# A change to a kernel

A Trainium2 kernel in Tile. Each change is traced through the code before it is run; then its result is given, and at the end why.

## The inputs

From the reference program:

~~~python
D_MODEL = 1024
BATCH = 1
SEQ = 256
DEPTH = 4
N_MIXERS = 3
D_FF = 2816
EPS = 1e-6
GDN_HEADS = 8
GDN_DK = 128
GDN_DV = 128
GDN_CONV = 4
GDN_CHUNK = 64
SC_WIDTH = 3
NSA_HEADS = 16
NSA_KV_HEADS = 4
NSA_GROUP = NSA_HEADS // NSA_KV_HEADS
NSA_DH = 64
CMP_BLOCK = 32
CMP_STRIDE = 16
CMP_HIDDEN = 256
SLC_BLOCK = 64
SLC_TOPK = 16
N_LOCAL = 2
WINDOW = 512
NSA_Q_BLOCK = 32
ROPE_THETA = 10000.0
NEG = -1e30
FORCE = 1e9
N_GDN = (DEPTH + 2) // 3
N_SC = (DEPTH + 1) // 3
N_NSA = DEPTH // 3
kernel_name = "hybrid_gdn_shortconv_nsa_macaron"
~~~

The reference program's inputs, by name, type and shape:

~~~text
x: float32 [1, 256, 1024]
positions: int32 [1, 256]
ffn_norm: float32 [4, 2, 1024]
ffn_w_gate_up: float32 [4, 2, 1024, 5632]
ffn_w_down: float32 [4, 2, 2816, 1024]
mixer_norm: float32 [4, 1024]
gdn_w_in: float32 [2, 1024, 4112]
gdn_conv_w: float32 [2, 4, 3072]
gdn_A_log: float32 [2, 8]
gdn_dt_bias: float32 [2, 8]
gdn_out_norm: float32 [2, 128]
gdn_w_out: float32 [2, 1024, 1024]
sc_w_in: float32 [1, 1024, 3072]
sc_conv_w: float32 [1, 3, 1024]
sc_w_out: float32 [1, 1024, 1024]
nsa_w_in: float32 [1, 1024, 2608]
nsa_q_norm: float32 [1, 64]
nsa_k_norm: float32 [1, 3, 64]
nsa_cmp_pe: float32 [1, 2, 32, 64]
nsa_cmp_w1: float32 [1, 2, 2048, 256]
nsa_cmp_b1: float32 [1, 2, 256]
nsa_cmp_w2: float32 [1, 2, 256, 64]
nsa_cmp_b2: float32 [1, 2, 64]
nsa_w_out: float32 [1, 1024, 1024]
~~~

## The kernel

This version passes the check below. Parts that the changes do not touch are left out, as marked.

~~~python
from contextlib import ExitStack
import concourse.bass as bass
import concourse.tile as tile
from concourse import mybir
from concourse._compat import with_exitstack
F32 = mybir.dt.float32
F32R = mybir.dt.float32r
BF16 = mybir.dt.bfloat16
I32 = mybir.dt.int32
AF = mybir.ActivationFunctionType
OP = mybir.AluOpType
AX = mybir.AxisListType
D = 1024
S = 256
DFF = 2816
KT = D // 128
# ... lines 17 to 23 left out
class Weights:
    ROOM, LOADS = 6, 4
    def __init__(self, tc, ctx):
        self.nc = tc.nc
        self.raw_pool = ctx.enter_context(tc.tile_pool(name="raw", bufs=self.LOADS))
        self.part_pool = ctx.enter_context(tc.tile_pool(name="parts", bufs=self.ROOM))
        self.srcs, self.halves, self.last, self.kept = [], [], {}, set()
        self.raw, self.parts = {}, {}
        self.loaded = self.high = self.low = self.retired = self.freed = 0
    def add(self, srcs, halves):
        first, piece = len(self.srcs), len(self.halves) // 2
        self.srcs += srcs
        for n, view in halves:
            self.last[first + n] = len(self.halves)
            self.halves.append((first + n, view))
        return list(range(piece, len(self.halves) // 2))
    def keep(self, srcs):
        first = len(self.srcs)
        self.srcs += srcs
        self.kept.update(range(first, len(self.srcs)))
        return list(range(first, len(self.srcs)))
# ... lines 45 to 50 left out
    def free(self):
        while self.freed < self.loaded and self.freed not in self.kept and self.last[self.freed] < self.low:
# ... lines 53 to 61 left out
    def load(self):
        while self.loaded < min(self.freed + self.LOADS, len(self.srcs)):
            src = self.srcs[self.loaded]
            raw = self.view(self.raw_pool.tile([128, 2048], F32, name="raw"), src.shape[1:])
# ... lines 66 to 75 left out
    def hi(self):
# ... lines 77 to 79 left out
        raw = self.half(g)
        self.parts[g] = [self.view(self.part_pool.tile([128, 1024], F32R, name=x), raw.shape[1:])
                         for x in ("whi", "wlo")]
        self.nc.scalar.activation(self.parts[g][0], raw, AF.Copy)
# ... lines 84 to 91 left out
    def ahead(self, i):
        while self.high < min(2 * i + 2, len(self.halves), self.retired + self.ROOM):
# ... lines 94 to 98 left out
        while self.low < self.high:
# ... lines 100 to 110 left out
def kernel_body(ctx, tc, plan, a, out):
    nc = tc.nc
    ctx.enter_context(tc.manual_schedule())
    const = ctx.enter_context(tc.tile_pool(name="const", bufs=1))
    big = ctx.enter_context(tc.tile_pool(name="big", bufs=1))
    work = ctx.enter_context(tc.tile_pool(name="work", bufs=2))
    psum = ctx.enter_context(tc.tile_pool(name="psum", bufs=1, space=bass.MemoryType.PSUM))
    W = Weights(tc, ctx)
    def bank(tag="acc"):
        return psum.tile([128, 512], F32, name=tag, tag=tag, bufs=4)
    def mid():
        return bank("mid")
    def b8(dt, name, shape=(KT, S)):
        return big.tile([128, *shape], dt, name=name, tag="b8", bufs=10)
    def t2(name, shape=(2, S), dt=F32):
        return work.tile([128, *shape], dt, name=name, tag="t2", bufs=8)
# ... lines 127 to 138 left out
        return ids
    def add_cols(w, c0, n):
        w = w.rearrange("(k p) n -> p k n", p=128)
        ids = []
        for c in range(c0, c0 + n, 512):
            ids += W.add([w[:, h:h + 4, c:c + 512] for h in (0, 4)],
                         [(h, lambda r, s=s: r[:, :, s * 256:(s + 1) * 256]) for s in range(2) for h in range(2)])
        return ids
    def add_wide(w, c):
        w = w.rearrange("(k p) n -> p k n", p=128)
        return W.add([w[:, h:h + 4, c:c + 512] for h in (0, 4)],
                     [(h, lambda r, s=s: r[:, 2 * s:2 * s + 2]) for h in range(2) for s in range(2)])
    steps = []
    for kind, layer, i in plan:
        if kind == "ffn":
            steps.append((add_pairs(a["ffn_w_gate_up"][layer, i]), add_rows(a["ffn_w_down"][layer, i], DFF)))
        if kind == "gdn":
            w = a["gdn_w_in"][i]
            steps.append((add_pairs(w[:, :2 * D]), add_pairs(w[:, 2 * D:4 * D]), add_rows(a["gdn_w_out"][i], D)))
        if kind == "nsa":
# ... lines 159 to 165 stand in the diff
            steps.append((add_pairs(w[:, D:]), add_cols(w, 0, D), add_rows(a["sc_w_out"][i], D)))
    W.load()
    ij = const.tile([128, 128], I32, name="ij")
    nc.gpsimd.iota(ij, pattern=[[1, 128]], base=0, channel_multiplier=-1)
    ident = const.tile([128, 128], F32, name="ident")
    nc.vector.tensor_scalar(ident, ij, 0.0, None, op0=OP.is_equal)
    ones = const.tile([128, 128], F32, name="ones")
    nc.vector.memset(ones, 1.0)
    neghalf = const.tile([128, 16], F32, name="neghalf")
    nc.vector.memset(neghalf, -0.5)
    x = const.tile([128, KT, S], F32, name="x")
    xin = b8(F32, "xin", (2, D))
    nc.scalar.dma_start(xin, a["x"][0].rearrange("(t p) d -> p t d", p=128))
    norm_rows = t2("norm_rows", (128,))[:96]
    nc.scalar.dma_start(norm_rows[:64], a["ffn_norm"].rearrange("l i (k p) -> (l i k) p", p=128))
    nc.scalar.dma_start(norm_rows[64:], a["mixer_norm"].rearrange("l (k p) -> (l k) p", p=128))
    p = bank()
    nc.tensor.transpose(p[:, :96], norm_rows, ident[:96, :96])
    norms = const.tile([128, 96], F32, name="norms")
    nc.vector.tensor_copy(norms, p[:, :96])
    for k in range(0, KT, 2):
        p = bank().rearrange("p (k t) -> p k t", k=2)
        for kk in range(2):
            for t in range(2):
                nc.tensor.transpose(p[:, kk, t * 128:(t + 1) * 128],
                                    xin[:, t, (k + kk) * 128:(k + kk + 1) * 128], ident)
# ... lines 192 to 194 left out
    def norm_start():
        n = Normed()
        n.hi, n.lo = b8(F32R, "xhi"), b8(F32R, "xlo")
        n.sq = b8(F32, "sq")
        return n
    def norm_hi(n, k, col):
        for kk in (k, k + 1):
            nc.scalar.activation(n.hi[:, kk], x[:, kk], AF.Copy, scale=norms[:, col + kk:col + kk + 1])
# ... lines 203 to 210 left out
    def norm_sums(n):
# ... lines 212 to 214 left out
        n.r = work.tile([128, 2], F32, name="rcol")
        nc.vector.tensor_scalar(n.r, p[:, :2], 1.0 / D, EPS, op0=OP.mult, op1=OP.add)
        nc.gpsimd.tensor_tensor(n.r, n.r, neghalf[:, :2], op=OP.pow)
    def norm_rows(n):
        dg = t2("dg", (2, 128))
        for t in range(2):
            nc.vector.tensor_scalar(dg[:, t], ident, n.r[:, t:t + 1], None, op0=OP.mult)
# ... lines 222 to 224 left out
        n.rb = work.tile([128, S], F32, name="rb")
        nc.vector.tensor_copy(n.rb, p)
    def mm3(o, w, x, first, last):
        nc.tensor.matmul(o, w[0], x[0], start=first, stop=False, skip_group_check=True)
        nc.tensor.matmul(o, w[0], x[1], start=False, stop=False, skip_group_check=True)
        nc.tensor.matmul(o, w[1], x[0], start=False, stop=last, skip_group_check=True)
    def pair(tag="acc"):
        return bank(tag).rearrange("p (s t) -> p s t", s=2)
    def rest(steps):
        while True:
# ... lines 235 to 238 left out
    def add_rows_steps(pieces, inputs, ktiles, scale, next_col):
        outs = [pair("mid") for _ in range(4)]
        nn = None
        for q, j in enumerate(pieces):
            last = q == len(pieces) - 1
# ... lines 244 to 246 left out
            for kk, m in ([(kk, m) for m in range(0, KT, 2) for kk in range(2)] if last else
# ... lines 248 to 250 left out
                for s in range(2):
                    sl = slice((m + s) * 128, (m + s + 1) * 128)
                    mm3(outs[m // 2][:, s], (hi[:, sl], lo[:, sl]), inputs(k), k == 0 and s == 0, k == ktiles - 1)
                if last and kk == 1:
                    nc.vector.scalar_tensor_tensor(x[:, m:m + 2], outs[m // 2], scale, x[:, m:m + 2],
# ... lines 256 to 270 left out
    def two_cols(j, acc, ks, n):
        for k in ks:
# ... lines 273 to 275 left out
            for s in range(2):
                mm3(acc[:, s], (hi[:, s], lo[:, s]), (n.hi[:, k], n.lo[:, k]), k == 0 and s == 0, k == KT - 1)
    def dense(j, n, between=None):
        acc = pair()
        W.use(j)
        two_cols(j, acc, range(4), n)
        if between:
            between()
        two_cols(j, acc, range(4, KT), n)
        W.retire(j)
        return acc
    def two_first(pieces, n):
        accs = [dense(pieces[0], n), pair()]
        W.use(pieces[1])
        for k in range(KT):
# ... lines 291 to 294 left out
            if k == 4:
                norm_rows(n)
                W.ahead(pieces[0] + 3)
            two_cols(pieces[1], accs[1], [k], n)
        W.retire(pieces[1])
        W.ahead(pieces[1] + 3)
        return accs
    def ffn(pieces, n, next_col, loads):
        gu, dn = pieces
        hh, hl = [], []
        def tail(m, acc):
# ... lines 306 to 308 left out
            nc.vector.tensor_mul(t, acc[:, 0], n.rb)
# ... lines 310 to 315 left out
            nc.vector.tensor_mul(h, acc[:, 1], sr)
            if m % 8 == 0:
                hh.append(b8(F32R, "hhi"))
                hl.append(b8(F32R, "hlo"))
            hi, lo = hh[m // 8][:, m % 8], hl[m // 8][:, m % 8]
            nc.scalar.activation(hi, h, AF.Copy)
            W.lo()
            nc.vector.tensor_sub(lo, h, hi)
        accs = two_first(gu, n)
        for m in range(2):
            tail(m, accs[m])
        for m in range(2, FT):
            acc = dense(gu[m], n)
            tail(m, acc)
# ... lines 330 to 333 left out
    def sc_consts():
# ... lines 335 to 337 left out
        nc.tensor.transpose(p[:, :24], sc_rows, ident[:24, :24])
        nc.vector.tensor_copy(sc_taps, p[:, :24])
    def sc(pieces, n, next_col):
        cx, bs, outs = pieces
        sc_consts()
        y = b8(F32, "sc_y")
        zh, zl = b8(F32R, "sc_zh"), b8(F32R, "sc_zl")
        def tail(m, acc, rb2):
# ... lines 346 to 348 left out
            nc.vector.tensor_mul(t, acc[:, 0], rb2)
            nc.vector.tensor_mul(c, acc[:, 1], t)
            W.lo()
            yc = t2("t_y")[:, 0]
            nc.scalar.activation(yc, c, AF.Copy, scale=sc_taps[:, 16 + m:17 + m])
# ... lines 354 to 359 left out
        accs = two_first(cx, n)
        rb2 = work.tile([128, S], F32, name="rb2", bufs=1)
        nc.vector.tensor_mul(rb2, n.rb, n.rb)
        for m in range(2):
            tail(m, accs[m], rb2)
        for m in range(2, KT):
            tail(m, dense(cx[m], n), rb2)
        for m in range(0, KT, 2):
            acc = dense(bs[m // 2], n)
            W.hi()
            z = t2("t_z")
            nc.vector.tensor_mul(z, acc, y[:, m:m + 2])
            W.hi()
            nc.scalar.activation(zh[:, m:m + 2], z, AF.Copy)
# ... lines 374 to 376 left out
        return add_rows_out(outs, lambda k: (zh[:, k], zl[:, k]), KT, 1.0, next_col)
# ... lines 378 to 380 left out
    dram = ctx.enter_context(tc.tile_pool(name="dram", bufs=1, space=bass.MemoryType.DRAM))
    def small(name, shape, dt=F32):
        return work.tile([128, *shape], dt, name=name, bufs=1)
    def gdn_masks():
# ... lines 385 to 413 left out
        if not hasattr(G, "identb"):
            G.identb = const.tile([128, 128], BF16, name="identb")
            nc.vector.tensor_copy(G.identb, ident)
# ... lines 417 to 419 left out
    def gdn_loads(g, i):
# ... lines 421 to 428 left out
        on = small("onorm", (1,))
# ... lines 430 to 434 left out
        p = mid()
        nc.tensor.transpose(p[:, :96], rows, ident[:96, :96])
# ... lines 437 to 439 left out
        nc.scalar.activation(g.ab[0], wab, AF.Copy)
        nc.vector.tensor_sub(g.ab[1], wab, g.ab[0])
        g.on = small("onhalf", (1,))
        nc.vector.tensor_scalar(g.on, on, 0.5, None, op0=OP.mult)
    def gdn_decays(g, n):
        p = mid()[:16, :S]
# ... lines 446 to 448 left out
        nc.scalar.activation(c, p, AF.Copy)
        yield
        p = mid()[:, :32].rearrange("p (t c) -> p t c", t=2)
        for t in range(2):
            nc.tensor.transpose(p[:, t], c[:, t * 128:(t + 1) * 128], ident[:16, :16])
# ... lines 454 to 482 left out
        nc.gpsimd.tensor_mul(g.g, q, eA[:, None, :].to_broadcast([128, 2, 8]))
        yield
        p = mid()[:, :32].rearrange("p (x t h) -> p x t h", x=2, t=2)
# ... lines 486 to 500 left out
    def tiles(j, n, engine=None):
        acc = pair()
        W.use(j)
        for k in range(KT):
            if k:
                yield
            two_cols(j, acc, [k], n)
            converted(k, engine)
        W.retire(j)
        return [acc]
    class Dense:
        def __init__(self, work):
            self.tails, self.done = [], 0
            self.steps, self.finished = self.run(work), False
        def run(self, work):
            for products, tail in work:
                acc = yield from products
                self.tails.append(tail(acc))
# ... lines 519 to 522 left out
        def fill(self, steps):
            for _ in range(steps):
                next(self.steps, None)
                self.done += 1
                self.pump()
        def until(self, step):
            self.fill(max(0, step - self.done))
        def meet(self, condition):
            while not condition():
                self.fill(1)
            print("met", self.done)
        def products(self):
            for _ in self.steps:
                self.done += 1
                self.pump()
    def l2(name, shape=(2, S), dt=F32):
        return work.tile([128, *shape], dt, name=name, tag="l2", bufs=5)
# ... lines 540 to 542 left out
    def conv_silu(t, taps, tiles, o):
        for s, m in enumerate(tiles):
            nc.scalar.activation(o[:, s], t[:, s], AF.Copy, scale=taps[:, 72 + m:73 + m])
        yield from wait(2)
# ... lines 547 to 551 left out
        yield from wait(4)
        nc.scalar.activation(t, o, AF.Tanh, scale=0.5)
        yield from wait(2)
        nc.vector.scalar_tensor_tensor(o, t, 1.0, o, op0=OP.add, op1=OP.mult)
    def four(tag="mid"):
        return bank(tag).rearrange("p (x c) -> p x c", x=4)
    def gdn(pieces, n, next_col, g):
        qk, vg, outs = pieces
# ... lines 560 to 562 left out
        for half in range(2):
            h = Gdn()
            h.ready, h.values = False, 0
            h.ga = b8(F32, "ga", (4, 2, 2, 128))
            k = b8(F32, "gk", (4, 4, 128))
            h.kE, h.kd, h.qd, h.g0 = (k[:, q] for q in range(4))
            H.append(h)
        def scaled(acc):
            while not hasattr(n, "rb"):
                yield
            t = t2("g_t")
            nc.vector.tensor_mul(t, acc, n.rb[:, None, :].to_broadcast([128, 2, S]))
            yield
            return t
        def head_in(h, acc):
            t = yield from scaled(acc)
            o = l2("g_qk")
            yield from conv_silu(t, g.taps, (h, 8 + h), o)
            yield from wait(3)
            QK[h] = o
        def head_mid(h):
            x, f = QK[h], H[h // 4]
            e = h % 4
            pk = mid().rearrange("p (t s c) -> p t s c", t=2, s=2)
            for t in range(2):
                for s in range(2):
                    nc.tensor.transpose(pk[:, t, s], x[:, s, t * 128:(t + 1) * 128], ident)
            pg = mid()[:, :256].rearrange("p (t c) -> p t c", t=2)
            for t in range(2):
                nc.tensor.matmul(pg[:, t], g.g[:, t, h:h + 1].to_broadcast([128, 128]), G.tri,
                                 start=t == 0, stop=False, skip_group_check=True)
            pa = mid().rearrange("p (t s c) -> p t s c", t=2, s=2)
            for t in range(2):
                c = slice(t * 128, (t + 1) * 128)
# ... lines 597 to 603 left out
            nc.scalar.activation(f.kd[:, e], pk[:, 0, 1], AF.Copy, scale=g.ekd[:, h:h + 1])
            nc.scalar.activation(f.kE[:, e], pk[:, 1, 1], AF.Copy, scale=g.egc[:, h:h + 1])
            nc.gpsimd.tensor_mul(f.qd[:, e], x[:, 0, 128:], eb)
            yield
            nc.tensor.matmul(pg, G.identb, G.neg, start=False, stop=True, skip_group_check=True)
# ... lines 609 to 611 left out
            nc.vector.tensor_mul(f.ga[:, e], pa, dm[:, :, None, :].to_broadcast([128, 2, 2, 128]))
            yield
        def vg_in(m, acc):
            h, e = H[m // 4], m % 4
            t = yield from scaled(acc)
            th, o = t2("g_th", (S,)), t2("g_v", (1, S))
            nc.scalar.activation(th, t[:, 1], AF.Tanh, scale=0.5)
            nc.vector.scalar_tensor_tensor(h.gates[e // 2][:, e % 2], th, 1.0, t[:, 1], op0=OP.add, op1=OP.mult)
            yield from conv_silu(t[:, :1], g.taps, (16 + m,), o)
            yield from wait(3)
            p = bank()[:, :256].rearrange("p (t c) -> p t c", t=2)
            for t in range(2):
                nc.tensor.transpose(p[:, t], o[:, 0, t * 128:(t + 1) * 128], ident)
            yield
            for t in range(2):
                nc.scalar.activation(h.v[:, 2 * e + t], p[:, t], AF.Copy, scale=h.sv[:, 2 * e + t:2 * e + t + 1])
            h.values += 1
        def lanes(q):
            h = H[q]
            i = b8(F32, "gi", (2, 8, 128))
            h.iv, h.ivt = i[:, 0], i[:, 1]
            w = b8(F32, "gv", (16, 128))
            h.v, h.S, h.u0 = w[:, :8], w[:, 8:12], None
            h.gates = [h.g0.rearrange("p (s t) c -> p s (t c)", s=2),
# ... lines 636 to 645 left out
            nc.vector.tensor_mul(h.B, h.B, nD[:, :, None].to_broadcast([128, 8, 128]))
            db = dram.tile([4, 8, 32, 32], F32, name="db", bufs=2)
            di = dram.tile([4, 8, 32, 32], F32, name="di", bufs=2)
            for b in range(4):
                r = slice(32 * b, 32 * b + 32)
# ... lines 651 to 657 left out
            V, T = X[:, 0], X[:, 1].rearrange("p e c -> p (e c)")
            nc.gpsimd.tensor_copy(V, G.eye32)
            yield from wait(3)
# ... lines 661 to 664 left out
            yield from wait(6)
            M = M.rearrange("p x (y c) -> p (x y) c", c=32)
            for k in range(31):
                e, c = k // 4 + 1, 31 - k
                t = T[:, :e * c].rearrange("p (e c) -> p e c", c=c)
                nc.gpsimd.tensor_mul(t, M[:, k:k + 1, k + 1:].to_broadcast([128, e, c]),
                                     V[:, :e, k:k + 1].to_broadcast([128, e, c]))
# ... lines 672 to 676 left out
            yield from wait(4)
            for b in range(4):
                r = slice(32 * b, 32 * b + 32)
                nc.sync.dma_start(h.iv[r, :, r], di[b].rearrange("h e c -> e h c"))
            yield from wait(16 if q == 0 else 10)
            h.ready = True
        def merges(q, tag):
# ... lines 684 to 686 left out
            for x in range(2):
                p = four(tag)
                for y in range(4):
                    nc.tensor.transpose(p[:, y], iv[x][:, y], ident)
                nc.scalar.activation(ivt[x], p, AF.Copy)
            yield
            for mask, last in ((G.m1, False), (G.m2, True)):
                pt = []
                for x in range(2):
                    p = four(tag)
# ... lines 697 to 699 left out
                    nc.vector.tensor_mul(pt[x], p, mask[:, None, :].to_broadcast([128, 4, 128]))
                yield
                for x in range(2):
                    p = four(tag)
                    for y in range(4):
                        nc.tensor.matmul(p[:, y], pt[x][:, y], iv[x][:, y], start=True, stop=True)
                    if not last:
                        p2 = four(tag)
# ... lines 708 to 712 left out
        def scan(q, tag):
# ... lines 714 to 717 left out
            def every(f):
                p = four(tag)
# ... lines 720 to 723 left out
            nc.vector.tensor_mul(v[:, :, 0], p, D[:, :, 0, None].to_broadcast([128, 4, 128]))
            p = every(lambda e, o: nc.tensor.matmul(o, h.kE[:, e], iv[:, 2 * e + 1], start=True, stop=True))
            nc.scalar.activation(wT, p, AF.Copy, scale=-1.0)
            yield
            p = every(lambda e, o: nc.tensor.matmul(o, h.kd[:, e], v[:, e, 0], start=True, stop=True))
            nc.scalar.activation(h.S, p, AF.Copy)
# ... lines 730 to 735 left out
            nc.vector.tensor_mul(v[:, :, 1], p, D[:, :, 1, None].to_broadcast([128, 4, 128]))
# ... lines 737 to 743 left out
        def finish(q, t, tag):
# ... lines 745 to 753 left out
            for e in range(4):
                nc.scalar.activation(o[:, e], h.o[t][:, e], AF.Copy, scale=rf[:, e:e + 1])
            yield
            p = four(tag)
            for e in range(4):
                nc.tensor.transpose(p[:, e], o[:, e], ident)
            c = slice(t * 128, (t + 1) * 128)
            for m in range(2):
                og = o[:, 2 * m:2 * m + 2]
                nc.vector.scalar_tensor_tensor(og, p[:, 2 * m:2 * m + 2], g.on, h.gates[m][:, :, c],
                                               op0=OP.mult, op1=OP.mult)
            if not z:
                z.extend((b8(F32R, "gzh"), b8(F32R, "gzl")))
            zh, zl = (y[:, 4 * q:4 * q + 4, c] for y in z)
            nc.scalar.activation(zh, o, AF.Copy)
            nc.vector.tensor_sub(zl, o, zh)
            yield
        dense = Dense([(tiles(qk[h], n, nc.gpsimd if h > 1 else None), lambda acc, h=h: head_in(h, acc[0])) for h in range(8)]
                      + [(tiles(vg[m], n), lambda acc, m=m: vg_in(m, acc[0])) for m in range(8)])
        dense.fill(10)
        norm_sums(n)
        dense.fill(2)
# ... lines 776 to 778 left out
        dense.fill(2)
        for _, steps in zip(decays, (2, 11, 2)):
            dense.fill(steps)
        for h in range(8):
            dense.meet(lambda: h in QK)
            for _, steps in zip(head_mid(h), (3, 3)):
                dense.fill(steps)
            if h % 4 == 3:
                dense.tails.append(lanes(h // 4))
                dense.pump()
        def during(chain, steps):
            for _ in chain:
                dense.fill(steps)
        dense.meet(lambda: H[0].ready)
        during(merges(0, "mid"), 2)
        dense.meet(lambda: H[0].values == 4)
# ... lines 795 to 800 left out
        during(outputs(0, "mid"), 2)
        dense.products()
        rows = add_rows_steps(outs, lambda k: (z[0][:, k], z[1][:, k]), KT, 1.0, next_col)
# ... lines 804 to 808 left out
        while not (H[1].ready and H[1].values == 4):
            dense.pump()
            filled(1)
        for chain, steps in ((merges(1, "acc"), 1), (outputs(1, "acc"), 1)):
# ... lines 813 to 817 left out
    def nsa_loads(g, i):
# ... lines 819 to 836 left out
        nc.scalar.activation(g.wg[0], w, AF.Copy)
        nc.vector.tensor_sub(g.wg[1], w, g.wg[0])
        p = mid()
        nc.tensor.transpose(p[:, :32], rows[:32, 0], ident[:32, :32])
        nc.tensor.transpose(p[:, 32:36], rows[:4, 1], ident[:4, :4])
        g.pe = small("npe", (36,))
        nc.vector.tensor_copy(g.pe, p[:, :36])
        if not hasattr(G, "identb"):
            G.identb = const.tile([128, 128], BF16, name="identb")
            nc.vector.tensor_copy(G.identb, ident)
# ... lines 847 to 850 left out
        g.cneg = small("ncneg", (2, 16))
        nc.vector.tensor_scalar(g.cneg, im, 0.0, -1e30, op0=OP.is_lt, op1=OP.mult)
        g.any = small("nany", (2,))
        nc.vector.tensor_scalar(g.any, im[:, :, 0], 0.0, None, op0=OP.is_ge)
# ... lines 855 to 857 left out
        T = l2("nang", (8, 32 * 2))
# ... lines 859 to 861 left out
        ang, n, v, sn, cs = (T[:, q].rearrange("p (t f) -> p t f", t=2) for q in range(1, 6))
# ... lines 863 to 870 left out
        nc.vector.scalar_tensor_tensor(cs, v, -1.0, v, op0=OP.mult, op1=OP.max)
        nc.vector.tensor_scalar(cs, cs, -1.0, PI / 2, op0=OP.mult, op1=OP.add)
        nc.scalar.activation(sn, v, AF.Sin)
        nc.scalar.activation(cs, cs, AF.Sin)
        yield
        c = b8(F32, "nsa_c", (1792,))
        g.rope = c[:, :768].rearrange("p (q x t d) -> p q x t d", q=3, x=2, t=2)
        g.vc = c[:, 768:1792].rearrange("p (g x d) -> p g x d", g=4, x=4)
        for q, w in ((0, 0), (1, 2), (2, 3)):
            for h in range(2):
                own, other = (g.rows[:, w, None, 32 * x:32 * x + 32].to_broadcast([128, 2, 32]) for x in (h, 1 - h))
                f = slice(32 * h, 32 * h + 32)
                nc.vector.tensor_mul(g.rope[:, q, 0, :, f], cs, own)
                nc.vector.scalar_tensor_tensor(g.rope[:, q, 1, :, f], sn, 2.0 * h - 1.0, other,
                                               op0=OP.mult, op1=OP.mult)
        nc.vector.tensor_mul(g.rows[:, 1], g.rows[:, 1], g.rows[:, 0])
        nc.gpsimd.memset(g.vc, 0.0)
    def wide(js, n, engine=None):
        accs = [bank(), bank()]
        for q, j in enumerate(js):
            W.use(j)
            for kk in range(4):
                k = 4 * q + kk
                wh, wl = W.part(j, kk)
                for t in range(2):
                    if k or t:
                        yield
                    xh, xl = (v[:, k, t * 128:(t + 1) * 128] for v in (n.hi, n.lo))
                    nc.tensor.matmul(accs[t], xh, wh, start=k == 0, stop=False)
                    nc.tensor.matmul(accs[t], xh, wl, start=False, stop=False)
                    nc.tensor.matmul(accs[t], xl, wh, start=False, stop=k == KT - 1)
                    converted(2 * kk + t, engine)
# ... lines 903 to 909 stand in the diff
        def gate_products():
            p = bank()[:48, :S]
            for k in range(KT):
                if k:
                    yield
                mm3(p, [v[:, k] for v in g.wg], (n.hi[:, k], n.lo[:, k]), k == 0, k == KT - 1)
            return p
        def gates_in(acc):
            c = t2("gate_rows", (S,))[:48]
            nc.scalar.activation(c, acc, AF.Copy)
            rh = small("nrh", (2,))
            nc.vector.tensor_scalar(rh, n.r, 0.5, None, op0=OP.mult)
            yield from wait(2)
            p = mid()[:, :96].rearrange("p (t c) -> p t c", t=2)
            for t in range(2):
                nc.tensor.transpose(p[:, t], c[:, t * 128:(t + 1) * 128], ident[:48, :48])
            yield
            for t in range(2):
                nc.scalar.activation(gates[:, t], p[:, t].rearrange("p (h x) -> p h x", x=3), AF.Tanh,
# ... lines 929 to 934 stand in the diff
            while not hasattr(n, "rb"):
                yield
            ev = t2("ev")
            nc.vector.tensor_mul(ev, acc, n.rb[:, None, :].to_broadcast([128, 2, S]))
            yield from wait(2)
            nc.gpsimd.dma_start(kv2[:64, s, 1::2], ev[64:])
            nc.gpsimd.dma_start(kv2[64:, s, 0::2, :S - 1], ev[:64, :, 1:])
            nc.scalar.activation(kv2[:64, s, 0::2], ev[:64], AF.Copy)
            nc.scalar.activation(kv2[64:, s, 1::2, :S - 1], ev[64:, :, 1:], AF.Copy)
            yield from wait(8 if s == 0 else 10)
            while s and "blk" not in ready:
                yield
            for h in range(2):
                src = kv2[:, s, :, 16 * h:16 * h + 240].rearrange("p g (c m l) -> p g c m l", c=15, l=2)[..., 0]
                pe = g.pe[:, None, 16 * s + 8 * h:16 * s + 8 * h + 8].to_broadcast([128, 15, 8])
                for q in range(4):
                    nc.vector.tensor_add(blk[h][:, :, q].rearrange("p m c -> p c m"), src[:, q], pe)
                yield
            ready.add(("blk", s))
        def compress(s, ws):
            while ("blk", s) not in ready:
                yield
            ph = mid()[:, :128].rearrange("p (x c) -> p x c", x=2)
# ... lines 958 to 966 stand in the diff
                W.release(ws[h])
            ready.add("blk")
            return ph
        hk = small("nhk", (2, 60))
        kc2 = small("nkc2", (4, 2, 16))
        def compressed(s, ph):
            z = t2("cz", (4, 2, 60))
            v, u, w = z[:, 0], z[:, 1], z[:, 2]
            for x in range(2):
                nc.vector.tensor_scalar(v[:, x], ph[:, x, :60], g.pe[:, 32 + 2 * s + x:33 + 2 * s + x], None, op0=OP.add)
            nc.vector.tensor_mul(u, v, v)
            nc.vector.tensor_scalar(u, u, 0.044715, 1.0, op0=OP.mult, op1=OP.add)
            nc.vector.tensor_mul(u, u, v)
            yield
            nc.scalar.activation(w, u, AF.Tanh, scale=GELU)
            yield from wait(2)
            if s == 0:
                nc.vector.scalar_tensor_tensor(hk, w, 1.0, v, op0=OP.add, op1=OP.mult)
                yield from wait(2)
                p = mid()
# ... lines 987 to 997 left out
                yield from wait(2)
                nc.vector.scalar_tensor_tensor(kc[:, 1], kc[:, 0], ms, g.rows[:60, 1], op0=OP.mult, op1=OP.mult)
                nc.vector.tensor_copy(kc[:, 0], kc[:, 1])
                nc.vector.memset(kc2, 0.0)
                yield from wait(2)
                p = mid()
                nc.tensor.transpose(p[:, :60], kc, ident[:60, :60])
                yield
                for x in range(2):
                    r = slice(64 * x, 64 * x + 64)
                    nc.vector.tensor_copy(kc2[r, :, x, :15], p[r, :60].rearrange("p (g c) -> p g c", c=15))
            else:
                nc.vector.scalar_tensor_tensor(w, w, 1.0, v, op0=OP.add, op1=OP.mult)
                hv = []
                for x in range(2):
# ... lines 1013 to 1015 left out
                    nc.vector.tensor_copy(hv[x][..., :15], h.to_broadcast([128, 4, 4, 15]))
                yield from wait(2)
                p = mid()[:, :256].rearrange("p (g d) -> p g d", g=4)
# ... lines 1019 to 1023 left out
                for x in range(4):
                    r = slice(32 * x, 32 * x + 32)
                    nc.vector.scalar_tensor_tensor(g.vc[r, :, x], p[r], 0.5,
                                                   g.rows[r, 5, None, :].to_broadcast([32, 4, 64]),
                                                   op0=OP.mult, op1=OP.add)
            ready.add(("compressed", s))
        kv = b8(F32, "kv", (2, 2, 512))
        kr = small("nkr", (2, 2, 4))
        kT = [b8(F32R, x, (2, 4, S)) for x in ("kTh", "kTl")]
        def root(r, t, scale):
# ... lines 1034 to 1036 left out
            yield from wait(3)
            nc.vector.tensor_scalar(r, r, n.r[:, t:t + 1], scale, op0=OP.mult, op1=OP.mult)
        def rotate(src, cos, sin, shape):
            c, b = t2("rot_c", shape[1:]), t2("rot_s", shape[1:])
            nc.vector.tensor_mul(c, src, cos.to_broadcast(shape))
            half = [*shape[:-1], 32]
            for h in range(2):
                f, o = slice(32 * h, 32 * h + 32), slice(32 - 32 * h, 64 - 32 * h)
                nc.vector.tensor_mul(b[..., f], src[..., o], sin[..., f].to_broadcast(half))
            return c, b
        def twice(x):
            return x[:, :, None, :].to_broadcast([128, 4, 2, 64])
        def branch_in(br, accs):
            for t in range(2):
                nc.scalar.activation(kv[:, t, br, :256], accs[t][:, :256], AF.Copy)
                nc.scalar.activation(kv[:, t, br, 256:], accs[t][:, 256:], AF.Copy, scale=n.r[:, t:t + 1])
                sq = t2("ksq", (4, 64))
                nc.scalar.activation(sq, accs[t][:, :256].rearrange("p (g d) -> p g d", d=64), AF.Square)
                yield from wait(2)
                nc.vector.tensor_reduce(kr[:, t, br], sq, axis=AX.X, op=OP.add)
                yield
            while br == 0:
                if ("kr", 1) in ready:
                    return
                yield
            for t in range(2):
                yield from root(kr[:, t], t, 1.0)
# ... lines 1064 to 1066 left out
                for b in range(2):
                    d = t2("kdup", (4, 2, 64))
                    nc.vector.tensor_mul(d, twice(y[:, b]),
                                         kr[:, t, b, :, None, None].to_broadcast([128, 4, 2, 64]))
                    yield from wait(2)
                    p = four()
                    for h in range(4):
                        nc.tensor.transpose(p[:, h], d[:, h], ident)
                    yield
                    c = slice(t * 128, (t + 1) * 128)
                    nc.scalar.activation(kT[0][:, b, :, c], p, AF.Copy)
                    yield
                    nc.vector.tensor_sub(kT[1][:, b, :, c], p, kT[0][:, b, :, c])
            ready.add(("kr", 1))
        Q = {}
        def queries_in(b, accs):
            f = Q[b] = Gdn()
            f.qr = b8(F32R, "qr", (8, S))
            qs = b8(F32, "qs", (2048,))
            f.qs = qs[:, :1024].rearrange("p (g t) -> p g t", t=S)
            f.pc = qs[:, 1024:1536].rearrange("p (t g c) -> p t g c", t=2, g=2)
            for t in range(2):
                c = slice(t * 128, (t + 1) * 128)
                x = accs[t].rearrange("p (h d) -> p h d", d=64)
                sq = t2("qsq", (8, 64))
                nc.scalar.activation(sq, x, AF.Square)
                yield
                r = work.tile([128, 8], F32, name="nqr")
                nc.vector.tensor_reduce(r, sq, axis=AX.X, op=OP.add)
                yield from root(r, t, 0.125)
                q = t2("qs", (8, 64))
                nc.vector.tensor_mul(q, x, r[:, :, None].to_broadcast([128, 8, 64]))
                y, sn = rotate(q, g.rope[:, 0, 0, t, None, :], g.rope[:, 0, 1, t, None, :], [128, 8, 64])
                yield from wait(2)
                p = four()
                for h in range(4):
                    nc.tensor.transpose(p[:, h], q[:, 2 * h:2 * h + 2], ident)
                yield
                nc.scalar.activation(f.qs[:, :, c], p, AF.Copy)
                nc.vector.tensor_add(y, y, sn)
                d = [t2("qd", (4, 2, 64), F32R) for _ in range(2)]
                for m in range(2):
                    ym = y[:, 4 * m:4 * m + 4]
                    nc.scalar.activation(d[m][:, :, 0], ym, AF.Copy)
                    nc.vector.tensor_sub(d[m][:, :, 1], ym, d[m][:, :, 0])
                yield from wait(3)
                for m in range(2):
                    p = four()
                    for h in range(4):
                        nc.tensor.transpose(p[:, h], d[m][:, h].bitcast(F32), ident)
                    yield
                    nc.scalar.activation(f.qr[:, 4 * m:4 * m + 4, c], p, AF.Copy)
# ... lines 1119 to 1170 stand in the diff
        zero = small("zero", (1,), BF16)
        nc.vector.memset(zero, 0.0)
        tag = "mid"
        def scores(h, t, x):
            nk = 128 * (t + 1)
            p = pair(tag)
            q = Q[h // 2].qr[:, 4 * (h % 2) + x, t * 128:(t + 1) * 128]
            nc.tensor.matmul(p[:, :, :nk], q, kT[0][:, :, h, :nk], start=True, stop=False, skip_group_check=True)
            nc.tensor.matmul(p[:, :, :nk], q, kT[1][:, :, h, :nk], start=False, stop=False, skip_group_check=True)
            nc.tensor.matmul(p[:, :, nk - 128:nk], G.identb, g.neg[:, None, :].to_broadcast([128, 2, 128]),
                             start=False, stop=True, skip_group_check=True)
            nm, sm = work.tile([128, 2], F32, name="nnm", bufs=4), work.tile([128, 2], F32, name="nsm", bufs=4)
            nc.vector.tensor_reduce(nm, p[:, :, :nk], axis=AX.X, op=OP.max, negate=True)
            e = P[h, t, x] = t2("np")
            for b in range(2):
                nc.scalar.activation(e[:, b, :nk], p[:, b, :nk], AF.Exp, bias=nm[:, b:b + 1],
                                     accum_out=sm[:, b:b + 1])
            yield
            nc.vector.reciprocal(sm, sm)
            nc.vector.tensor_mul(sm, sm, gates[:, t, 4 * h + x, 1:])
            for b in range(2):
                nc.vector.tensor_scalar(e[:, b, :nk], e[:, b, :nk], sm[:, b:b + 1], None, op0=OP.mult)
        def turned(h, t, x):
            e = P.pop((h, t, x))
            pt = bank(tag).rearrange("p (b k c) -> p b k c", b=2, k=2)
            for b in range(2):
                for k in range(t + 1):
                    nc.tensor.transpose(pt[:, b, k], e[:, b, k * 128:(k + 1) * 128], ident)
            o = PT[h, t, x] = t2("npt", (2, 2, 128))
            if x % 2:
                nc.vector.tensor_copy(o[:, :, :t + 1], pt[:, :, :t + 1])
            else:
                nc.scalar.activation(o[:, :, :t + 1], pt[:, :, :t + 1], AF.Copy)
        def values(h, t, x):
            if (t, x) == (0, 0):
                PO[h] = pair()
                nc.tensor.matmul(PO[h], G.identb, zero[:, :1, None].to_broadcast([128, 2, S]), start=True, stop=False,
                                 skip_group_check=True)
            c = slice(t * 128, (t + 1) * 128)
            o = PO[h][64 * (x % 2):64 * (x % 2) + 64, x // 2, c]
            pt = PT.pop((h, t, x))
            for b in range(2):
# ... lines 1213 to 1230 stand in the diff
                dense.meet(lambda: ("queries", 1) in ready)
# ... lines 1232 to 1239 stand in the diff
            if 1 <= q <= len(items):
                next(running.pop(0), None)
            if 2 <= q < len(items) + 2:
# ... lines 1243 to 1251 stand in the diff
    cols = []
    for kind, layer, i in plan:
        cols.append((layer * 2 + i) * 8 if kind == "ffn" else 64 + layer * 8)
    cols.append(None)
    n = norm_start()
    for k in range(0, KT, 2):
        norm_hi(n, k, cols[0])
        norm_lo(n, k, cols[0])
    norm_squares(n)
    W.ahead(2)
    def loads_of(kind, i):
        return gdn_loads(g, i) if kind == "gdn" else nsa_loads(g, i) if kind == "nsa" else iter(())
    g = Gdn()
    rest(loads_of(plan[0][0], plan[0][2]))
    for q, (kind, layer, i) in enumerate(plan):
        if kind == "ffn":
            then = (plan[q + 1:q + 2] or plan[:1])[0]
            n = ffn(steps[q], n, cols[q + 1], loads_of(then[0], then[2]))
        if kind == "gdn":
            n = gdn(steps[q], n, cols[q + 1], g)
# ... lines 1272 to 1275 left out
    for t in range(2):
        for h in range(2):
            p = bank()
            for k in range(4):
                nc.tensor.transpose(p[:, k * 128:(k + 1) * 128], x[:, 4 * h + k, t * 128:(t + 1) * 128], ident)
# ... lines 1281 to 1293 left out
def build(inputs, plan=PLAN):
# ... lines 1295 to 1297 left out
    from concourse import mybir as _mybir
# ... lines 1299 to 1305 left out
    outs = [nc.dram_tensor(f"out_{i}_dram", shape, _mybir.dt.from_np(_np.dtype(dtype)),
                           kind="ExternalOutput").ap() for i, (shape, dtype) in enumerate(_OUTS)]
    with _tile.TileContext(nc) as tc:
        kernel_body(tc, plan, args, outs[0])
    return nc, arrays
def kernel(**inputs):
    from concourse.bass_utils import run_bass_kernel_spmd as _run
# ... lines 1313 to 1315 left out
~~~

## The check

Each version is built for the chip and then run in the instruction-level simulator with its race detector on. The run must end, and the outputs must be finite and agree with the reference within bounds. A version can fail by a data race, a semaphore race, a deadlock, NaN or inf, wrong values, a read of memory that it has not written, or a refusal by the build. The simulator fills memory that was never written with NaN and refuses most reads of bytes that still belong to an earlier tile. Tile gives a tile its slot at its first write; tiles of one tag take their slots in the order in which the code first writes them, while other ready work may be reordered; a deadlock over slots is found when the kernel is built.

## Change 1, to the kernel above

~~~diff
--- before.py
+++ after.py
@@ -159,7 +159,7 @@
             w = a["nsa_w_in"][i]
             w1 = a["nsa_cmp_w1"][i].rearrange("s (h m p) n -> s h p m n", h=2, p=128)
             steps.append((add_wide(w, 1536), add_wide(w, 2048), add_wide(w, 0), add_cols(w, 1024, 512),
-                          W.keep([w1[0, 0], w1[0, 1]]), add_wide(w, 512), W.keep([w1[1, 0], w1[1, 1]]),
+                          add_wide(w, 512), W.keep([w1[0, 0], w1[0, 1]]), W.keep([w1[1, 0], w1[1, 1]]),
                           add_rows(a["nsa_w_out"][i], D)))
         if kind == "sc":
             w = a["sc_w_in"][i]
@@ -903,7 +903,7 @@
             W.retire(j)
         return accs
     def nsa(pieces, n, next_col, g):
-        sel, win, q0, cc, w1k, q1, w1v, outs = pieces
+        sel, win, q0, cc, q1, w1k, w1v, outs = pieces
         ready = set()
         gates = small("ngates", (2, 16, 3))
         r2 = small("nr2", (2,))
@@ -929,6 +929,7 @@
                                      scale=rh[:, t:t + 1])
             yield
             nc.vector.tensor_scalar(gates, gates, 0.5, 0.5, op0=OP.mult, op1=OP.add)
+            ready.add("gates")
         kv2 = b8(F32, "kv2", (2, 4, S))
         blk = [l2("blk", (8, 4, 15)) for _ in range(2)]
         def cc_in(s, acc):
@@ -958,9 +959,9 @@
             for h in range(2):
                 w1 = W.plain(ws[h])
                 for x in range(2):
-                    if h + x:
-                        yield
                     for m in range(8):
+                        if m % 4 == 0 and h + x + m:
+                            yield
                         nc.tensor.matmul(ph[:, x, :60], w1[:, m, x * 128:(x + 1) * 128],
                                          blk[h][:, m].rearrange("p g c -> p (g c)"), start=h + x + m == 0,
                                          stop=h == 1 and m == 7, skip_group_check=True)
@@ -1119,52 +1120,55 @@
             ready.add(("queries", b))
             while ("compressed", 1) not in ready or ("compressed", 0) not in ready:
                 yield
-            for t in range(2):
-                yield from compressed_weights(b, t)
+            yield from compressed_weights(b)
             ready.add(("pc", b))
-        def compressed_weights(b, t):
+        def compressed_weights(b):
             f = Q[b]
-            p = mid()[:, :128].rearrange("p (h c) -> p h c", c=16)
-            for i in range(4):
-                nc.tensor.matmul(p[:, 2 * i:2 * i + 2], f.qs[:, i, t * 128:(t + 1) * 128], kc2[:, 2 * b + i // 2],
-                                 start=True, stop=True)
-            s = t2("cs", (8, 16))
-            yield
-            nc.vector.tensor_add(s, p, g.cneg[:, t, None, :].to_broadcast([128, 8, 16]))
-            m = work.tile([128, 8], F32, name="ncm")
+            p = mid()[:, :256].rearrange("p (t h c) -> p t h c", t=2, c=16)
+            for t in range(2):
+                for i in range(4):
+                    nc.tensor.matmul(p[:, t, 2 * i:2 * i + 2], f.qs[:, i, t * 128:(t + 1) * 128],
+                                     kc2[:, 2 * b + i // 2], start=True, stop=True)
+            s = t2("cs", (2, 8, 16))
+            yield
+            for t in range(2):
+                nc.vector.tensor_add(s[:, t], p[:, t], g.cneg[:, t, None, :].to_broadcast([128, 8, 16]))
+            m = work.tile([128, 2, 8], F32, name="ncm")
             nc.vector.tensor_reduce(m, s, axis=AX.X, op=OP.max)
-            nc.vector.tensor_sub(s, s, m[:, :, None].to_broadcast([128, 8, 16]))
-            pc = t2("pc", (8, 32))
+            nc.vector.tensor_sub(s, s, m[:, :, :, None].to_broadcast([128, 2, 8, 16]))
+            pc = t2("pc", (2, 8, 32))
             nc.gpsimd.memset(pc, 0.0)
             yield
             nc.scalar.activation(s, s, AF.Exp)
             yield
             nc.vector.tensor_reduce(m, s, axis=AX.X, op=OP.add)
             nc.vector.reciprocal(m, m)
-            nc.vector.scalar_tensor_tensor(m, gates[:, t, 8 * b:8 * b + 8, 0], g.any[:, t:t + 1], m,
-                                           op0=OP.mult, op1=OP.mult)
-            nc.vector.tensor_mul(pc[:, :, :16], s, m[:, :, None].to_broadcast([128, 8, 16]))
+            for t in range(2):
+                nc.vector.scalar_tensor_tensor(m[:, t], gates[:, t, 8 * b:8 * b + 8, 0], g.any[:, t:t + 1], m[:, t],
+                                               op0=OP.mult, op1=OP.mult)
+            nc.vector.tensor_mul(pc[..., :16], s, m[:, :, :, None].to_broadcast([128, 2, 8, 16]))
             yield from wait(2)
-            p = mid()[:, :256].rearrange("p (g c) -> p g c", g=2)
-            for h in range(2):
-                nc.tensor.transpose(p[:, h], pc[:, 4 * h:4 * h + 4], ident)
-            yield
-            nc.scalar.activation(f.pc[:, t], p, AF.Copy)
+            p = four()
+            for t in range(2):
+                for h in range(2):
+                    nc.tensor.transpose(p[:, 2 * t + h], pc[:, t, 4 * h:4 * h + 4], ident)
+            yield
+            nc.scalar.activation(f.pc, p.rearrange("p (t g) c -> p t g c", t=2), AF.Copy)
         def cc_item(s):
             return tiles(cc[s], n), lambda acc: cc_in(s, acc[0])
         dense = Dense([(wide(sel, n, nc.gpsimd), lambda accs: branch_in(0, accs)),
                        (wide(win, n, nc.gpsimd), lambda accs: branch_in(1, accs)),
                        (wide(q0, n, nc.gpsimd), lambda accs: queries_in(0, accs)),
                        (gate_products(), gates_in), cc_item(0), cc_item(1),
+                       (wide(q1, n, nc.gpsimd), lambda accs: queries_in(1, accs)),
                        (compress(0, w1k), lambda ph: compressed(0, ph)),
-                       (wide(q1, n, nc.gpsimd), lambda accs: queries_in(1, accs)),
                        (compress(1, w1v), lambda ph: compressed(1, ph))])
         dense.fill(10)
         norm_sums(n)
         dense.fill(2)
         norm_rows(n)
         nc.vector.scalar_tensor_tensor(r2, n.r, 1.0 / 64, n.r, op0=OP.mult, op1=OP.mult)
-        dense.meet(lambda: ("queries", 0) in ready and ("kr", 1) in ready)
+        dense.meet(lambda: ("queries", 0) in ready and ("kr", 1) in ready and "gates" in ready)
         z = []
         items = [(h, t, x) for h in range(4) for t in range(2) for x in range(4)]
         P, PT, PO = {}, {}, {}
@@ -1213,18 +1217,18 @@
                 for k in range(t + 1):
                     nc.tensor.matmul(o, kv[:, k, b, 256 + 64 * h:320 + 64 * h], pt[:, b, k], start=False,
                                      stop=False, skip_group_check=True)
-            if (t, x) == (1, 3):
-                for q in range(2):
-                    for y in range(2):
-                        nc.tensor.matmul(PO[h][:, y, q * 128:(q + 1) * 128], g.vc[:, h, 2 * y:2 * y + 2],
-                                         Q[h // 2].pc[:, q, h % 2], start=False, stop=True, skip_group_check=True)
-                if not z:
-                    z.extend((b8(F32R, "nzh"), b8(F32R, "nzl")))
-                hs = slice(2 * h, 2 * h + 2)
-                nc.scalar.activation(z[0][:, hs], PO[h], AF.Copy)
-                nc.vector.tensor_sub(z[1][:, hs], PO[h], z[0][:, hs])
+        def head_out(h):
+            for q in range(2):
+                for y in range(2):
+                    nc.tensor.matmul(PO[h][:, y, q * 128:(q + 1) * 128], g.vc[:, h, 2 * y:2 * y + 2],
+                                     Q[h // 2].pc[:, q, h % 2], start=False, stop=True, skip_group_check=True)
+            if not z:
+                z.extend((b8(F32R, "nzh"), b8(F32R, "nzl")))
+            hs = slice(2 * h, 2 * h + 2)
+            nc.scalar.activation(z[0][:, hs], PO[h], AF.Copy)
+            nc.vector.tensor_sub(z[1][:, hs], PO[h], z[0][:, hs])
         rows = add_rows_steps(outs, lambda k: (z[0][:, k], z[1][:, k]), KT, 1.0, next_col)
-        taken = 0
+        taken, done = 0, 0
         running = []
         for q in range(len(items) + 3):
             if q == 16:
@@ -1232,8 +1236,6 @@
             if q == 19:
                 dense.meet(lambda: not dense.tails)
                 tag = "acc"
-            if q == 10:
-                dense.meet(lambda: ("pc", 0) in ready)
             if q < len(items):
                 running.append(scores(*items[q]))
                 next(running[-1])
@@ -1243,9 +1245,12 @@
                 turned(*items[q - 2])
             if 3 <= q:
                 values(*items[q - 3])
+            while 8 * done + 10 <= q and ("pc", done // 2) in ready:
+                head_out(done)
+                done += 1
             if dense.tails or not dense.finished:
                 dense.fill(3)
-            elif tag == "acc" and taken < 8 * ((q - 4) // 8):
+            elif tag == "acc" and taken < 8 * done:
                 next(rows)
                 taken += 1
         return rest(rows)
~~~

### Trace

1. The hunks, in order.
- Hunks 1 and 2: `add_wide(w, 512)` (`q1`) moves ahead of `W.keep` of `w1k`, and the unpacking follows. This touches the order of the `raw` pool (`LOADS` = 4).
- Hunk 3: `ready.add("gates")` ends `gates_in`.
- Hunk 4: `compress` yields 7 times instead of 3, with the same matmuls on `ph` (tag `mid`).
- Hunk 5: `compressed_weights` handles both `t` at once. `p`, `cs`, `ncm` and `pc` double, and the second `p` becomes `four()`. The `Dense` list puts `q1` before `compress(0)`, and the meet adds `"gates"`.
- Hunk 6: the end of `values` becomes `head_out(h)`, touching `PO[h]` (tag `acc`), `z` (tag `b8`) and `f.pc`.
- Hunks 7 and 8: the meet on `("pc", 0)` at `q == 10` goes, a `while` calls `head_out`, and `taken` is bound by `8 * done`.

2. Weight order. Do sources come in the order of use? Added: sel, win, q0, cc, q1, w1k, w1v, outs. Used by `Dense`: sel, win, q0, gates, cc0, cc1, q1, w1k, w1v. The orders agree. `free` stops at a kept source, so the four kept sources fill all `LOADS` = 4 slots until `W.release(ws[h])`. `compress(0)` needs `("blk", 0)`, set by the tail `cc_in(0)`, which waits on no weight. `compress(1)` needs `("blk", 1)`, which needs `"blk"`, set at the end of `compress(0)`. That chain has no cycle. The bodies of `plain` and `release` are left out.

3. `compress`. The test `m % 4 == 0 and h + x + m` fires at m = 0 and 4 of the four (h, x) pairs, less the first: 7 yields. `start=h + x + m == 0` still marks one matmul in the bank, and x = 0 and x = 1 write columns 0..59 and 64..123. `ph` stays live for longer; step 7 counts it.

4. `compressed_weights`, shapes and writers. First `p` is 2·8·16 = 256 fp32 columns; each matmul writes 32 disjoint columns with `start=True`. The Trainium skill, "PSUM — Partial Sum Buffer", states that such a start clears bits and leaves data, so all eight outputs survive. `cs` is 1024 B and `pc` 2·8·32·4 = 2048 B, equal to the default `t2` shape (2, 256), so the slot does not grow. `nc.gpsimd.memset(pc, 0.0)` writes SBUF and covers the columns 16..31 that the transposes read. Each transpose takes 4·32 = 128 columns into `p[:, 2 * t + h]`; the copy views `(t g)` with t outermost, matching `f.pc` as `p (t g c)`, 512 columns from `qs[:, 1024:1536]`. Every vector operand has at most three free dims and one PSUM input. `gates` is written by an earlier item, and the meet on `"gates"` precedes the first `scores`.

5. When does `("pc", 0)` arrive? It needs `("compressed", 1)`, the tail of the last item. Products after the gates: cc0 8 steps, cc1 8, q1 16, compress(0) 8, a wait on `cc_in(1)` of at least 2, compress(1) 8. `gates_in` spans about 4 pumps, so the meet leaves roughly 45 product steps, then about 6 for `compressed(1)` and about 7 for `compressed_weights`. At `dense.fill(3)` a trip, that is near q = 19. The meet at q = 16 on `("queries", 1)` is met earlier and forces nothing. At q = 19 `dense.meet(lambda: not dense.tails)` drains `queries_in(0)` and `queries_in(1)`, whose last lines set both `("pc", b)`. So `head_out(0)` is traced between about q = 17 and q = 19, against q = 10 before.

6. Tag `acc`, 4 banks. `PO[h]` is first written at item 8h, q = 8h + 3: 3, 11, 19, 27. `PO[0]` is now held until `head_out(0)`. With `PO[0]` alone, `wide(q1)` takes 2 banks: 3 live. Its steps 13..28 after the meet fall at q ≈ 4..9, and `queries_in(1)` reads `accs[1]` some 15 steps on, near q = 14. From q = 11 that is at most `PO[0]`, `PO[1]` and `accs[1]`: 3 of 4. Does another tile ask then? `compress` and the tails use `mid`, and `cc` tiles come before `q1`. None asks. At q = 19 `tag` turns to `acc`: `scores` takes one bank, `turned` one, `values` opens `PO[2]`. If `PO[0]` and `PO[1]` are both still held, `scores` p and `turned` pt fill banks 3 and 4. `PO[2]` waits for a release, and p is freed by `tensor_reduce` and the two `Exp`, traced before and needing only the matmuls of `scores`. The wait is met, and the `while` then drains heads 0 and 1.

7. Tag `mid`, 4 banks. Long holders: `ph`, from its first matmul to the first lines of `compressed`, and the `p` tiles of tails, held over one yield (two in `branch_in`). `ph` of s = 0 is read before `compress(1)` writes its own. The tiles of `scores` and `turned` have all readers traced before their first yield. At worst `ph` and two `p` tiles of tails make 3, leaving one bank to rotate. `outs` takes all 4 only after `tag == "acc"`, when the tails are empty.

8. Tag `t2`, 8 slots. The loop holds `np` twice and `npt` twice at most. Both `compressed_weights` now run together with `cs` and `pc` each: 8, with `cz` already read. Earlier, `queries_in(1)` holds `q`, `rot_c`, `rot_s` and two `qd` beside `cz` of `compressed(0)`; the loop part at a `fill` point is `np` of q and q−1 and one `npt`, so the total reaches 9 if all coincide. `q` and `rot_s` have their last readers traced before `qd` is written, which brings it to 7. The exact interleave rests on `pump` and `wait`, which are left out.

9. Tag `b8`, 10 slots. Live: `xhi`, `xlo`, `nsa_c`, `kv2`, `kv`, two `kT`, two `qr`, two `qs`, which is 11. Resolution: `xhi` and `xlo` are last read by `wide(q1)`, before `Q[1].qr` is first written, so 9 are live. `kv2` ends with `cc_in(1)`, and `z` adds 2 later: 10. The count fits.

10. The `while` and `rows`. With `8 * done + 10 <= q`, head h closes at q ≥ 8h + 10, the trip of its last `values`: head 2 at 26, head 3 at 34, the last q. At done = 4 the test 42 ≤ 34 stops it. `taken < 8 * done`, one step a trip from q = 19 (done = 2), reaches at most 16 by q = 34, within the heads written at the 8 steps a head of the old bound. `rest(rows)` follows `head_out(3)`. The accumulation into `PO[h]` keeps its bits, since the bank is its own while live.

11. Weighing. No step shows a certain fault. The open risk is a slot cycle found at build, first on `acc`, full at q = 19 if `PO[0]` and `PO[1]` are both still held, then on `t2`. The riskiest new access is `head_out` reading `Q[h // 2].pc`, closed by `("pc", done // 2) in ready`, with `dense.meet(lambda: not dense.tails)` at q = 19 ensuring every head is closed. The forecast is a pass.

Verdict before the run: it passes the check (chance of passing: 73 in 100).

### Result

The version passed the check.

## Why change 1 passed

A near version deadlocked:

~~~text
DeadlockException: Deadlock detected!
Tile raw_15968 (needed by I-15969, InstDMACopy from kernel.py::68) is waiting for a slot of tag 'raw' (without tag= or offset=, a tile's tag is its name) of pool 'raw' (bufs=4); all of that tag's slots are held by raw_15389, raw_15453, raw_15559, raw_15637.
Tile ncm_15769 (needed by I-15770, InstTensorReduce from kernel.py::1137) is waiting for a slot of tag 'ncm' (without tag= or offset=, a tile's tag is its name) of pool 'work' (bufs=1); all of that tag's slots are held by ncm_15762.
If the tiles on a line above must be live at the same time, raise bufs= for their tag or give some of them another tag.
  line 1318, in kernel: nc, arrays = build(inputs)
[cut]
~~~

From that version to this one:

~~~diff
--- before.py
+++ after.py
@@ -1134,5 +1134,5 @@
             for t in range(2):
                 nc.vector.tensor_add(s[:, t], p[:, t], g.cneg[:, t, None, :].to_broadcast([128, 8, 16]))
-            m = work.tile([128, 2, 8], F32, name="ncm", bufs=1)
+            m = work.tile([128, 2, 8], F32, name="ncm")
             nc.vector.tensor_reduce(m, s, axis=AX.X, op=OP.max)
             nc.vector.tensor_sub(s, s, m[:, :, :, None].to_broadcast([128, 2, 8, 16]))
~~~

The tightest place is the tag `ncm`. Both tails `queries_in(0)` and `queries_in(1)` spin in `while ("compressed", 1) not in ready or ("compressed", 0) not in ready`, so both enter `compressed_weights` together and advance yield by yield. Each writes its `m` with the max `tensor_reduce`, yields twice, then rewrites it with the add `tensor_reduce` and last reads it in `nc.vector.tensor_mul(pc[..., :16], s, m[...])`. Two `ncm` tiles are therefore live at once. The line `m = work.tile([128, 2, 8], F32, name="ncm")` takes the two slots of `tc.tile_pool(name="work", bufs=2)`: two needed, two given.

The near version had `bufs=1` on that line. Its message names the result: ncm_15769, needed by the `InstTensorReduce` I-15770, waits for the single slot held by ncm_15762. Under `tc.manual_schedule()` the later vector instructions that would free ncm_15762 likely stand behind that reduce, which closes the cycle. The wait of raw_15968 for a `raw` slot is likely a consequence of the same stall; the message does not tie the two. The rule, live tiles of a tag must not exceed `bufs`, comes from the message; the count comes from the code. A deadlock found while building gives no program. A run on a chip: not run.

The trace in hindsight. The trace never counted the tag `ncm`: step 8 saw that "Both `compressed_weights` now run together" but applied it to `t2` alone, so two tiles in two slots went unchecked. Steps 6, 7 and 10 carried the forecast. Step 9 holds: the second `qr` and `qs` are first written in the tail `queries_in(1)`, after the last read of `xhi` and `xlo`, so 9 are live, and 9 − 1 + 2 is 10 once `kv2` has ended. Step 8 is false in "The loop holds `np` twice": `scores` of item q writes its `np` before `turned(*items[q - 2])` reads that of item q − 2, so three are live, beside one `npt`; the loop's total of 4 stands. Step 5 times the meet by `gates_in` alone, but the meet also needs `("queries", 0)`: counted the same way, `queries_in(0)` spans at least 24 steps after `wide(q0)` against about 12 for the gates, so fewer than its 45 product steps remain, and the trips that steps 5 and 6 derive from that figure come out too late. Steps 2, 5 and 8 rested on left-out lines. The result settles the doubts on `acc` and `t2` for this build.

To carry over. When a change makes two instances of one generator resume on the same condition, count for every tag it allocates, the small ones too, the tiles held across a `yield` against that tag's `bufs`, including the pool default.
